# A change to a kernel

A Trainium2 kernel in raw Bass. Each change is traced through the code before it is run; then its result is given, and at the end why.

## The inputs

From the reference program:

~~~python
D_MODEL = 1024
BATCH = 1
SEQ = 512
DEPTH = 1
CHUNK = 64
N_PREV_CHUNKS = 8
HEAD_DIM = 64
N_HEADS_A = 8
REL_CLIP = 128
N_HEADS_B = 8
N_KV_B = 2
N_IDX_HEADS = 8
IDX_DIM = 64
TOPK_MAX = 256
Q_BLOCK = 128
ROPE_THETA = 500000.0
ROT_DIM = HEAD_DIM // 4
D_FF = 2816
EPS = 1e-6
WIDTH_A = N_HEADS_A * HEAD_DIM
WIDTH_B = N_HEADS_B * HEAD_DIM
WIDTH_KV_B = N_KV_B * HEAD_DIM
SPLIT_SIZES = (WIDTH_A, WIDTH_A, WIDTH_A,
               WIDTH_B, WIDTH_KV_B, WIDTH_KV_B,
               N_IDX_HEADS * IDX_DIM, IDX_DIM,
               N_IDX_HEADS,
               D_MODEL, D_MODEL)
D_IN = sum(SPLIT_SIZES)
N_MIXERS = 2
SB_HEADS = 16
SB_HEAD_DIM = D_MODEL // SB_HEADS
LRU_WIDTH = D_MODEL
LRU_BLOCKS = 16
LRU_BLOCK_W = LRU_WIDTH // LRU_BLOCKS
LRU_C = 8.0
CONV_W = 4
NORM_EPS = 1e-6
_drawn_inputs = setup_inputs
def setup_inputs(seed=0):
    out = dict(first_inputs(seed))
    for name, value in second_inputs(seed + 1).items():
        if name != "x":
            out[name + "_2"] = value
    return out
def setup_inputs(seed=0):
    import zlib
    import numpy as np
    out = dict(_drawn_inputs(seed))
    spreads = {}
    factors = {'n1_g': 4.362,
     'n2_g': 4.548,
     'rel_bias': 4.402,
     'n3_g': 6.512,
     'l0_ff1_norm_2': 6.249,
     'l0_mix_norm_2': 4.459,
     'l0_sb_q_norm_2': 8.0,
     'l0_sb_k_norm_2': 8.0,
     'l0_ff2_norm_2': 8.0}
    for name, (base, spread) in spreads.items():
        noise = np.random.default_rng([zlib.crc32(name.encode()), seed]).standard_normal(out[name].shape)
        drawn = base * np.exp(spread * noise) if base else spread * noise
        out[name] = __import__('jax').numpy.asarray(drawn.astype(out[name].dtype))
    for name, factor in factors.items():
        out[name] = (out[name] * factor).astype(out[name].dtype)
    return out
~~~

## The kernel

This version passes the check below. Parts that the changes do not touch are left out, as marked.

~~~python
from contextlib import ExitStack
import numpy as np
import concourse.bass as bass
from concourse import mybir
F32, F32R, BF16 = mybir.dt.float32, mybir.dt.float32r, mybir.dt.bfloat16
ACT, ALU = mybir.ActivationFunctionType, mybir.AluOpType
P = 128
TOK = 512
D = 1024
DT = D // P
FT = 2816 // P
QT = TOK // P
HD = 64
HEADS = 8
SB_HEADS = 16
CHUNK = 64
TOPK = min(256, TOK // 4)
EPS = 1e-6
NSLOT = 4
AHEAD = 2
UK = 8
DOWN = [(0, 8), (8, 16), (16, FT)]
UP_UNITS, DOWN_UNITS = 2 * FT, len(DOWN) * DT
PROJ_UNITS, GATE_UNITS, QKV_UNITS, OUT_UNITS = 23, 3 * DT, 3 * DT, DT
FFN_UNITS = UP_UNITS + DOWN_UNITS
U_FFN1 = 0
U_PROJ = U_FFN1 + FFN_UNITS
U_GATE = U_PROJ + PROJ_UNITS
U_OUT = U_GATE + GATE_UNITS
U_FFN2 = U_OUT + OUT_UNITS
U_FFN3 = U_FFN2 + FFN_UNITS
U_QKV = U_FFN3 + FFN_UNITS
U_SBO = U_QKV + QKV_UNITS
U_FFN4 = U_SBO + OUT_UNITS
UNITS = U_FFN4 + FFN_UNITS
FFN_BASE = [U_FFN1, U_FFN2, U_FFN3, U_FFN4]
FFN_RES, MIX_RES = [0, 2, 3, 5], [1, 4]
S_START, S_FFN1, S_MIX1, S_FINAL, S_FFN3, S_MIX2 = range(6)
T_START, T_FFN1, T_MIX1, T_FINAL, T_FFN3, T_MIX2 = range(6)
G_FINAL = 6
FFN_STAT = [S_START, S_MIX1, S_FINAL, S_MIX2]
FFN_INPUT = [T_START, T_MIX1, T_FINAL, T_MIX2]
KI, QI, KB, VB, QB, QA, KA, VA = range(8)
PROJ = [(KI, 0)] + [(what, t) for what in (QI, QA, KA, VA) for t in range(4)] + [
    (KB, 0), (VB, 0), (QB, 0), (QB, 1), (QB, 2), (QB, 3)]
PROJ_ALONE = 17
ROPE = [n for n, (what, _) in enumerate(PROJ) if what in (KI, QI, KB, QB)]
VALUES = [n for n, (what, _) in enumerate(PROJ) if what in (VA, VB)]
QUERY = (QI, QB, QA)
INDEX = [(i, h) for i in range(1, QT) for h in range(HEADS)]
INDEX_FROM, INDEX_EACH = 6, 3
ROUNDS = TOPK // 8
TOP_FROM, TOP_EACH = 8, 4
STEPS = [(br, i, h) for br in range(2) for i in range(QT) for h in range(HEADS)]
HALF = len(STEPS) // 2
GROUPS = 2 * QT
VALUE_BUFFER = (2, 0, 2, 0, 0)
LAST_STEP = len(STEPS) + 3
BETWEEN = len(PROJ) - PROJ_ALONE + 2 * DT
PROJ_STEPS = HALF - 2
def filled(m):
    if m < 0:
        return 0
    first = (len(PROJ) - PROJ_ALONE) * UK
    if m < PROJ_STEPS:
        return first * (m + 1) // PROJ_STEPS
    return first + 2 * DT * UK * (m + 1 - PROJ_STEPS) // (LAST_STEP + 1 - PROJ_STEPS)
STARTS = [next(m for m in range(LAST_STEP + 1) if filled(m) > UK * n) for n in range(BETWEEN)]
ENDS = [next(m for m in range(LAST_STEP + 1) if filled(m) >= UK * (n + 1)) for n in range(BETWEEN)]
FILL = [(10, 2), (10, 2)]
FAR = -1e30
OUTSIDE = -3.0e38
TAKEN = -3.2e38
TAKEN_BELOW = -3.1e38
def program(nc, weights, consts, consts_b, ropes, rel, gain_cols, head_gains, x, out):
    with ExitStack() as ctx:
        build(nc, ctx, weights, consts, consts_b, ropes, rel, gain_cols, head_gains, x, out)
def build(nc, ctx, weights, consts, consts_b, ropes, rel, gain_cols, head_gains, x, out):
    size = {F32: 4, F32R: 4, BF16: 2}
    fixed = [(nc.sbuf_base + 63) // 64 * 64]
    def place(name, shape, dt=F32, where=fixed):
        tensor = nc.alloc_sbuf_tensor_at(name, shape, dt, offset=where[0])
        where[0] += (int(np.prod(shape[1:])) * size[dt] + 31) // 32 * 32
        assert where[0] <= nc.sbuf_usable_end
        return tensor
# ... lines 86 to 96 left out
    X = place("x_sb", [P, DT, TOK])
    xn_hi = place("xn_hi", [P, DT, TOK], F32R)
    xn_lo = place("xn_lo", [P, DT, TOK], F32R)
    raw = [place(f"raw{s}", [P, UK, P]) for s in range(NSLOT)]
    w_hi = [place(f"w_hi{s}", [P, UK, P], F32R) for s in range(NSLOT)]
    w_lo = [place(f"w_lo{s}", [P, UK, P], F32R) for s in range(NSLOT)]
    rstd = place("rstd", [P, TOK])
    ssq = place("ssq", [P, TOK])
# ... lines 105 to 109 left out
    at = [region]
# ... lines 111 to 113 left out
    at = [region]
    first_squares = place("first_squares", [P, DT, TOK], F32, at)
    to_round = place("to_round", [P, 3, P], F32, at)
    at = [region]
# ... lines 118 to 135 left out
    at = [region]
    gates = place("gates", [P, 2 * DT, TOK], F32, at)
    at = [region + 12 * TOK * 4]
    m_hi = place("m_hi", [P, DT, TOK], F32R, at)
    m_lo = place("m_lo", [P, DT, TOK], F32R, at)
    def gate(j):
        return gates[:, (j + 12) % 16, :]
    width = [TOK - P * j for j in range(QT)]
    col = [0, width[0], width[0] + width[1] + width[3], width[0] + width[1]]
    SBW = sum(width)
    at = [region]
# ... lines 147 to 152 left out
    sp = [place(f"sp_{part}", [P, SBW], F32R, at) for part in ("hi", "lo")]
# ... lines 154 to 156 left out
    at = [region + 2 * FT * TOK * 4 + 2 * TOK * 4]
    qk_sq += [[place(f"k_sq_{part}", [P, TOK], F32R, at) for part in ("hi", "lo")]]
    PS = ctx.enter_context(nc.psum_tensor("ps", [P, 8, TOK], F32))
# ... lines 160 to 172 left out
    S = {name: ctx.enter_context(nc.semaphore(name)) for name in names}
    raw_landed = [ctx.enter_context(nc.semaphore(f"raw_landed{s}")) for s in range(NSLOT)]
    x_landed = [ctx.enter_context(nc.semaphore(f"x_landed{k}")) for k in range(DT)]
    def evacuated_1(n):
        what, t = PROJ[n]
        if n in ROPE:
            return S["rope_scaled"], ROPE.index(n) + 1
        if n in VALUES:
            return S["v_made"], VALUES.index(n) + 1
        return S["plain_made"], 1 + t + 4 * (what == KA)
    def evacuated_between(n):
        if n < len(PROJ) - PROJ_ALONE:
            return evacuated_1(PROJ_ALONE + n)
        return S["gate_in"], n + PROJ_ALONE - len(PROJ) + 1
    def unit_between(n):
        return U_PROJ + PROJ_ALONE + n
    def evacuated_2(n):
        t, c = divmod(n, 3)
        return (S["sv_made"], t + 1) if c == 2 else (S["qk_made"], 2 * t + c + 1)
    block = ctx.enter_context(nc.Block())
    @block.sync
    def _(sp):
        def load(u, s):
            sp.dma_start(raw[s][:, :, :], weights[u]).then_inc(raw_landed[s], 16)
        def load_next(turn, s):
            sp.wait_ge(S["lo_done"], NSLOT * turn + (s + 1 - NSLOT))
            load(NSLOT * turn + s, s)
        load(0, 0)
        sp.dma_start(gains[:, :, :], gain_cols).then_inc(S["gains_in"], 16)
        for k in range(DT):
            sp.dma_start(X[:, k, :], x[:, k, :]).then_inc(x_landed[k], 16)
            if k == 5:
                load(1, 1)
        load(2, 2)
        sp.dma_start(const[:, :, :], consts[:, 0:3]).then_inc(S["consts_in"], 16)
        sp.dma_start(to_round[:, :, :], consts[:, 3:6]).then_inc(S["to_round_in"], 16)
        sp.dma_start(const_b[:, :, :], consts_b).then_inc(S["consts_in"], 16)
        load(3, 3)
        sp.dma_start(head_gain[:, 0:2], head_gains).then_inc(S["head_gains_in"], 16)
        with sp.Fori(1, UNITS // NSLOT) as it:
            for s in range(NSLOT):
# ... lines 214 to 216 left out
        for n in range(DT):
            sp.wait_ge(S["x_updated"], DT * FFN_RES[3] + n + 1)
            sp.dma_start(out[:, n, :], X[:, n, :]).then_inc(S["stored"], 16)
        sp.wait_ge(S["stored"], 16 * DT)
    @block.gpsimd
    def _(pool):
        def rest(turn, s):
            pool.wait_ge(S["hi_done"], NSLOT * turn + (s + 1))
            nc.gpsimd.tensor_tensor(w_lo[s][:, :, :], raw[s][:, :, :], w_hi[s][:, :, :].bitcast(F32),
                                    ALU.subtract).then_inc(S["lo_done"], 1)
        with pool.Fori(0, UNITS // NSLOT) as it:
            for s in range(NSLOT):
                rest(it, s)
        for s in range(UNITS % NSLOT):
            rest(UNITS // NSLOT, s)
    @block.tensor
    def _(pe):
        def unit(u, s, outs, tiles, before=None, start=True, stop=True, part=None):
            k0, k1 = part or (0, len(tiles))
            if k0 == 0:
# ... lines 237 to 250 left out
        def mean_square(stat):
            pe.wait_ge(S["ssq_done"], DT * (stat + 1))
            pe.matmul(PS[:, mean_bank(stat), :], mean_all, ssq[:, :], start=True, stop=True)\
              .then_inc(S["ms_done"], 1)
        def first_unit_waits(t, stat):
            def before(k):
                if k == DT - 1 and stat != S_START:
                    mean_square(stat)
                    if stat == S_FINAL:
                        pe.wait_ge(S["ssq2_done"], DT)
                        pe.matmul(PS[:, 5, :], mean_all, scratch[:, 0, :], start=True, stop=True)\
                          .then_inc(S["ms2_done"], 1)
                pe.wait_ge(S["xn_lo_done"], DT * t + k + 1)
            return before
        def ffn_up(n):
            def tile(F, j, before=None):
                u = FFN_BASE[n] + 2 * F
                for g in range(2):
                    unit(u + g, (FFN_BASE[n] + 2 * j + g) % NSLOT, [2 * j + g] * UK, xn, before if g == 0 else None)
            if n:
                pe.wait_ge(S["x_updated"], DT * FFN_RES[n])
            def first_mean(k):
                if k == 1:
                    pe.wait_ge(S["consts_in"], 32)
                    mean_square(S_START)
            tile(0, 0, first_unit_waits(FFN_INPUT[n], FFN_STAT[n]))
            tile(1, 1, first_mean if n == 0 else None)
            with pe.Fori(1, FT // 2) as it:
                for j in range(2):
                    pe.wait_ge(S["h_made"], 2 * it + (FT * n + j - 1))
                    tile(2 * it + j, j)
        def residual(u0, kinds, tiles, ready, freed, freed0):
            def body(it):
                for j in range(4):
                    pe.wait_ge(freed, 4 * it + (freed0 + j - 3))
                    for c, (k0, k1) in enumerate(kinds):
                        n_u = 4 * len(kinds)
                        at_unit = j * len(kinds) + c
                        unit(n_u * it + (u0 + at_unit), (u0 + at_unit) % NSLOT, [j] * (k1 - k0), tiles[k0:k1],
                             (lambda k, k0=k0: ready(k0 + k)) if j == 0 else None,
                             start=(c == 0), stop=(c == len(kinds) - 1))
            with pe.Fori(0, 2) as it:
                body(it)
        def ffn_down(n):
            def ready(k):
                if k == 0:
                    pe.wait_ge(S["h_lo_done"], FT * n + FT - 1)
                if k == FT - 1:
                    pe.wait_ge(S["h_lo_done"], FT * n + FT)
            pe.wait_ge(S["h_made"], FT * n + FT - 1)
            freed, freed0 = (S["x_updated"], DT * FFN_RES[n]) if n else (S["ssq_done"], DT * S_FFN1)
            residual(FFN_BASE[n] + UP_UNITS, DOWN,
                     [(h_hi[:, k, :], h_lo[:, k, :]) for k in range(FT)], ready, freed, freed0)
# ... lines 304 to 355 left out
        def between(m):
            for g in range(filled(m - 1), filled(m)):
                n, k = divmod(g, UK)
                u = unit_between(n)
                if k == 0 and n >= 2:
                    pe.wait_ge(*evacuated_between(n - 2))
                unit(u, u % NSLOT, [2 + n % 2] * UK, xn, part=(k, k + 1))
# ... lines 363 to 414 left out
        def merge():
            pe.wait_ge(S["o_lo_done"], GROUPS - 1)
            def last_group(k):
                if k == 4:
                    pe.wait_ge(S["o_lo_done"], GROUPS)
            o = [(o_hi[br][:, k, :], o_lo[br][:, k, :]) for br in range(2) for k in range(4)]
            for n in range(DT):
                b, u = 4 * (n % 2), U_GATE + 2 * DT + n
                if n >= 2:
                    pe.wait_ge(S["merged"], n - 1)
                unit(u, u % NSLOT, [b] * 4 + [b + 1] * 4, o, last_group if n == 0 else None)
        def mixer_out_1():
            pe.wait_ge(S["gate_in"], 2 * DT)
            pe.wait_ge(S["merged"], DT - 1)
            residual(U_OUT, [(0, DT)], [(m_hi[:, k, :], m_lo[:, k, :]) for k in range(DT)],
                     lambda k: pe.wait_ge(S["m_lo_done"], k + 1), S["x_updated"], DT * MIX_RES[0])
        def project(k0, k1):
            for g in range(k0, k1):
                n, k = divmod(g, UK)
                if k == 0 and n >= 2:
                    pe.wait_ge(*evacuated_2(n - 2))
                unit(U_QKV + n, (U_QKV + n) % NSLOT, [4 + n % 2] * UK, xn,
                     first_unit_waits(T_FFN3, S_FFN3) if n == 0 else None, part=(k, k + 1))
        def head_mean_square(t, c):
            pe.wait_ge(S["qk_sq_split"], 2 * t + c + 1)
            if t == 0 and c == 0:
                pe.wait_ge(S["rms_done"], S_FFN3 + 1)
            if t and c == 0:
                pe.wait_ge(S["sv_split"], t)
            if t and c == 1:
                pe.wait_ge(S["qk_ln"], 2 * t)
            pe.matmul(PS[:, 6 + c, :], mean_head_r, qk_sq[c][0][:, :], start=True, stop=False)
            pe.matmul(PS[:, 6 + c, :], mean_head_r, qk_sq[c][1][:, :], start=False, stop=True)\
              .then_inc(S["qk_ms"], 1)
        def turn_values(t):
            pe.wait_ge(S["sv_made"], t + 1)
            pe.wait_ge(S["qk_ln"], 2 * t + 1)
            for i in range(QT):
                last = pe.transpose(PS[:, 6, P * i:P * (i + 1)], scratch[:, 6, P * i:P * (i + 1)], ident)
            last.then_inc(S["sv_turned"], 1)
        def three(out, a, b, start):
            pe.matmul(out, a[0], b[0], start=start, stop=False, skip_group_check=True)
            pe.matmul(out, a[0], b[1], start=False, stop=False, skip_group_check=True)
            return pe.matmul(out, a[1], b[0], start=False, stop=True, skip_group_check=True)
        def stick_scores(h):
            r, b = HD * (h % 2), h // 2 % 2
            pe.wait_ge(S["qk_split"], 2 * (h // 2) + 2)
            if h:
                pe.wait_ge(S["w_done"], h)
            for j in range(QT):
                three(ps_flat[:, col[j]:col[j] + width[j]],
                      [k[r:r + HD, b, P * j:P * (j + 1)] for k in sb_k],
                      [q[r:r + HD, b, P * j:TOK] for q in sb_q], j < 3)
            for j in (0, 2):
                pe.matmul(ps_flat[:, col[j]:col[j] + P], ident_b, far_b,
                          start=False, stop=True, skip_group_check=True)
            apart = col[3] - col[1]
            two = ps_flat[:, col[1]:col[1] + 2 * apart].rearrange("p (b n) -> p b n", n=apart)[:, :, 0:P]
            pe.matmul(two, ident_b, far_b.unsqueeze(1).broadcast_to([P, 2, P]),
                      start=False, stop=True, skip_group_check=True).then_inc(S["z_done"], 1)
        def cumulate(h):
            pe.wait_ge(S["sp_split"], h + 1)
            for j in range(QT):
                for k in range(j, QT):
                    to = col[j] + P * (k - j)
                    for part in sp:
                        last = pe.matmul(ps_flat[:, to:to + width[k]], (minus_upto_r if k == j else minus_ones_r),
                                         part[:, col[k]:col[k] + width[k]],
                                         start=False, stop=True, skip_group_check=True)
            last.then_inc(S["cum_done"], 1)
        def weigh(h):
            pe.wait_ge(S["w_split"], h + 1)
            pe.wait_ge(S["sv_split"], h // 2 + 1)
            if h:
                pe.wait_ge(S["so_lo_done"], h)
            for j in range(QT):
                last = three(PS[:, 3, P * j:TOK], [v[:, h // 2 % 2, j, :] for v in sb_v],
                             [w[:, col[j]:col[j] + width[j]] for w in sb_w], j == 0)
            last.then_inc(S["sb_pv"], 1)
        so = [(so_hi[:, k, :], so_lo[:, k, :]) for k in range(DT)]
        def out_part(n, k0, k1):
            unit(U_SBO + n, (U_SBO + n) % NSLOT, [(n + 4) % 8] * DT, so,
                 lambda k: pe.wait_ge(S["so_lo_done"], 2 * k + 2), part=(k0, k1))
        def mixer_2():
            pairs = SB_HEADS // 2
            pe.wait_ge(S["x_updated"], DT * (FFN_RES[2] + 1))
            project(0, 2 * UK + 3)
            head_mean_square(0, 0)
            project(2 * UK + 3, 2 * UK + 5)
            head_mean_square(0, 1)
            project(2 * UK + 5, 3 * UK)
            for h in range(SB_HEADS):
                t, odd = divmod(h, 2)
                at = (3 * (t + 1)) * UK + 12 * odd
                before, behind = FILL[odd]
                stick_scores(h)
                if t + 1 < pairs:
                    if odd:
                        project(at, at + before)
                    else:
                        project(at, at + 2)
                        turn_values(t)
                        project(at + 2, at + before)
                else:
                    if not odd:
                        turn_values(t)
                    if h == SB_HEADS - 2:
                        pe.wait_ge(*evacuated_2(3 * pairs - 1))
                    if h == SB_HEADS - 1:
                        pe.wait_ge(S["sv_split"], pairs)
                    out_part(2 * odd, 0, pairs - 2)
                    out_part(2 * odd + 1, 0, 3)
                if h:
                    weigh(h - 1)
                if odd and t + 1 < pairs:
                    head_mean_square(t + 1, 1)
                cumulate(h)
                if t + 1 < pairs:
                    project(at + before, at + before + behind)
                    if not odd:
                        head_mean_square(t + 1, 0)
                else:
                    out_part(2 * odd + 1, 3, pairs - 2)
            for n in range(2):
                out_part(n, pairs - 2, pairs - 1)
            weigh(SB_HEADS - 1)
            for n in range(2, 4):
                out_part(n, pairs - 2, pairs - 1)
            for n in range(4):
                out_part(n, pairs - 1, pairs)
            for n in range(4, DT):
                out_part(n, 0, DT)
        ffn_up(0)
        ffn_down(0)
        projection_1()
        attention_1()
        merge()
# ... lines 552 to 560 left out
    def _(act):
        def copy(dst, src):
            return nc.scalar.activation(dst, src, ACT.Copy)
        def round_weights(u, s, turn):
            act.wait_ge(raw_landed[s], 16 * turn + 16)
            if not (isinstance(u, int) and u < NSLOT):
                act.wait_ge(S["unit_done"], u + (1 - NSLOT))
            copy(w_hi[s][:, :, :], raw[s][:, :, :]).then_inc(S["hi_done"], 1)
        def ahead(u):
            if u + AHEAD < UNITS:
                round_weights(u + AHEAD, (u + AHEAD) % NSLOT, (u + AHEAD) // NSLOT)
        def ahead_in_loop(it, per, u0, j):
            v = u0 + j + AHEAD
            round_weights(per * it + v, v % NSLOT, (per // NSLOT) * it + v // NSLOT)
        def root_mean_square(stat):
            act.wait_ge(S["ms_done"], stat + 1)
            nc.scalar.activation(scratch[:, 6, :], PS[:, mean_bank(stat), :], ACT.Sqrt, bias=eps_col[:, 0:1])\
              .then_inc(S["rms_done"], 1)
            if stat == S_FINAL:
                act.wait_ge(S["m2_scaled"], 1)
                nc.scalar.activation(scratch[:, 5, :], scratch[:, 4, :], ACT.Sqrt, bias=eps_col[:, 0:1])\
                  .then_inc(S["rms2_done"], 1)
        def first_square(k):
            nc.scalar.activation(first_squares[:, k, :], X[:, k, :], ACT.Square).then_inc(S["sq_done"], 1)
        def square(k, b, stat, n_before):
            if not isinstance(n_before, int) or n_before >= 2:
                act.wait_ge(S["ssq_done"], n_before + (DT * stat - 1))
            nc.scalar.activation(scratch[:, 4 + b, :], X[:, k, :], ACT.Square).then_inc(S["sq_done"], 1)
            if stat == S_FINAL:
                act.wait_ge(S["ssq2_done"], n_before)
                nc.scalar.activation(scratch[:, 1, :], X[:, k, :], ACT.Square,
                                     scale=gains[:, G_FINAL, bass.ds(k, 1)]).then_inc(S["sq2_done"], 1)
        def round_input(k, t):
            nc.scalar.activation(xn_hi[:, k, :], X[:, k, :], ACT.Copy, scale=gains[:, t, bass.ds(k, 1)])\
              .then_inc(S["xn_hi_done"], 1)
        def ffn_up(n):
            def tile(F, j, first=False):
                u = FFN_BASE[n] + 2 * F if isinstance(F, int) else None
                if first:
# ... lines 600 to 620 left out
        def residual(u0, per, r, t, stat):
            with act.Fori(0, 2) as it:
                for j in range(4):
                    for c in range(per):
                        ahead_in_loop(it, 4 * per, u0, j * per + c)
                    tail(4 * it + j, j % 2, r, t, stat)
        def tail(k, b, r, t, stat):
            act.wait_ge(S["x_updated"], k + (DT * r + 1))
            square(k, b, stat, k)
            round_input(k, t)
# ... lines 631 to 650 left out
        def copy_values(n):
            if n not in VALUES:
                return
            v = VALUES.index(n)
            act.wait_ge(S["v_turned"], v + 1)
            dst = vb[:, :, :] if v == 4 else va[:, :, P * v:P * (v + 1)]
            copy(dst, PS[:, 7, :].rearrange("p (i n) -> p i n", i=QT)).then_inc(S["v_copied"], 1)
        def attention_1():
            for m in range(LAST_STEP + 1):
# ... lines 660 to 679 left out
                if m % HEADS == 3 and m > HEADS:
                    g = m // HEADS - 1
                    br, i = g // QT, g % QT
                    act.wait_ge(S["o_turned"], g + 1)
                    copy(o_hi[br][:, :, P * i:P * (i + 1)], PS[:, g % 2, :].rearrange("p (c n) -> p c n", c=4))\
                        .then_inc(S["o_hi_done"], 1)
                if m - 3 in ENDS and ENDS.index(m - 3) < len(PROJ) - PROJ_ALONE:
                    copy_values(PROJ_ALONE + ENDS.index(m - 3))
        def merge():
            def sigmoids(n):
                for j in (2 * n, 2 * n + 1):
                    act.wait_ge(S["gate_in"], j + 1)
                    nc.scalar.activation(gate(j), gate(j), ACT.Sigmoid).then_inc(S["gate_sig"], 1)
            sigmoids(0)
            for n in range(DT):
                ahead(U_GATE + 2 * DT + n)
                if n + 1 < DT:
                    sigmoids(n + 1)
                act.wait_ge(S["merged"], n + 1)
                copy(m_hi[:, n, :], scratch[:, 5 + n % 2, :]).then_inc(S["m_hi_done"], 1)
        def mixer_2():
            pairs = SB_HEADS // 2
            def head_square(t, c):
                act.wait_ge(S["qk_made"], 2 * t + c + 1)
                nc.scalar.activation(scratch[:, 4 + c, :], scratch[:, c, :], ACT.Square)\
                  .then_inc(S["qk_sq_done"], 1)
                if t:
                    act.wait_ge(S["qk_ms"], 2 * t + c - 1)
                act.wait_ge(S["qk_sq_done"], 2 * t + c + 1)
                copy(qk_sq[c][0][:, :], scratch[:, 4 + c, :]).then_inc(S["qk_sq_hi"], 1)
            def head_rms(t, c):
                act.wait_ge(S["qk_ms"], 2 * t + c + 1)
                nc.scalar.activation(scratch[:, 4 + c, :], PS[:, 6 + c, :], ACT.Ln, bias=eps_col[:, 0:1])\
                  .then_inc(S["qk_ln"], 1)
                act.wait_ge(S["qk_ln"], 2 * t + c + 1)
                nc.scalar.activation(scratch[:, 4 + c, :], scratch[:, 4 + c, :], ACT.Exp, scale=-0.5)\
                  .then_inc(S["qk_inv"], 1)
            def round_values(t):
                act.wait_ge(S["sv_turned"], t + 1)
                copy(sb_v[0][:, t % 2, :, :], PS[:, 6, :].rearrange("p (i n) -> p i n", i=QT))\
                    .then_inc(S["sv_hi"], 1)
            def round_out(h):
                r = HD * (h % 2)
                act.wait_ge(S["sb_pv"], h + 1)
                copy(so_hi[r:r + HD, h // 2, :], PS[r:r + HD, 3, :]).then_inc(S["so_hi_done"], 1)
            ahead(U_QKV)
            root_mean_square(S_FFN3)
            ahead(U_QKV + 1)
            act.preload_act_table_set("natural_log_exp_and_others")
            head_square(0, 0)
            head_square(0, 1)
            ahead(U_QKV + 2)
            head_rms(0, 0)
            head_rms(0, 1)
            for h in range(SB_HEADS):
                t, odd = divmod(h, 2)
                act.wait_ge(S["z_done"], h + 1)
                if h:
                    act.wait_ge(S["w_split"], h)
                nc.scalar.activation(sb_e[:, :], ps_flat[:, 0:SBW], ACT.Abs).then_inc(S["abs_done"], 1)
                act.wait_ge(S["abs_done"], h + 1)
                nc.scalar.activation(sb_e[:, :], sb_e[:, :], ACT.Exp, scale=-1.0).then_inc(S["e_done"], 1)
                act.wait_ge(S["e_done"], h + 1)
                nc.scalar.activation(sb_e[:, :], sb_e[:, :], ACT.Ln, bias=one_col[:, 0:1]).then_inc(S["l_done"], 1)
                if not odd:
                    round_values(t)
                    if t + 1 < pairs:
                        ahead(U_QKV + 3 * (t + 1))
                        ahead(U_QKV + 3 * (t + 1) + 1)
                        head_square(t + 1, 0)
                    else:
                        ahead(U_SBO)
                        ahead(U_SBO + 1)
                elif t + 1 < pairs:
                    head_square(t + 1, 1)
                    ahead(U_QKV + 3 * (t + 1) + 2)
                if h:
                    round_out(h - 1)
                if odd and t + 1 < pairs:
                    head_rms(t + 1, 1)
                act.wait_ge(S["cum_done"], h + 1)
                nc.scalar.activation(sb_e[:, :], ps_flat[:, 0:SBW], ACT.Exp).then_inc(S["w_done"], 1)
                if not odd and t + 1 < pairs:
                    head_rms(t + 1, 0)
            round_out(SB_HEADS - 1)
            for k in range(DT):
                if k + 2 < DT:
                    ahead(U_SBO + k + 2)
                tail(k, k % 2, MIX_RES[1], T_MIX2, S_MIX2)
        round_weights(0, 0, 0)
        for k in range(DT):
            act.wait_ge(x_landed[k], 16)
            if k == 0:
                act.wait_ge(S["gains_in"], 16)
# ... lines 774 to 791 left out
        for u in range(FFN_BASE[3] + UP_UNITS, UNITS):
            ahead(u)
    @block.vector
    def _(dve):
        def multiply(dst, p, q):
            return nc.vector.tensor_tensor(dst, p, q, ALU.mult)
        def scale_two(dst, p, scalar, q):
            return nc.vector.scalar_tensor_tensor(dst, p, scalar, q, ALU.mult, ALU.mult)
        def reciprocal_rms(stat):
            dve.wait_ge(S["rms_done"], stat + 1)
            nc.vector.reciprocal(rstd[:, :], scratch[:, 6, :]).then_inc(S["rstd_ready"], 1)
            dve.wait_ge(S["rstd_ready"], stat + 1)
        def zero_ssq(stat):
            nc.vector.memset(ssq[:, :], 0.0).then_inc(S["ssq_zeroed"], 1)
            dve.wait_ge(S["ssq_zeroed"], stat + 1)
        def tail(k, b, t, stat):
            add_square(k, scratch[:, 4 + b, :], stat)
            split_input(k, t)
        def add_square(k, squares, stat):
            dve.wait_ge(S["sq_done"], k + (DT * stat + 1))
            if not (isinstance(k, int) and k + stat == 0):
                dve.wait_ge(S["ssq_done"], k + DT * stat)
            nc.vector.tensor_tensor(ssq[:, :], ssq[:, :], squares, ALU.add).then_inc(S["ssq_done"], 1)
            if stat == S_FINAL:
                dve.wait_ge(S["sq2_done"], k + 1)
                nc.vector.tensor_tensor(scratch[:, 0, :], scratch[:, 0, :], scratch[:, 1, :], ALU.add)\
                    .then_inc(S["ssq2_done"], 1)
        def split_input(k, t):
            dve.wait_ge(S["xn_hi_done"], k + (DT * t + 1))
            nc.vector.scalar_tensor_tensor(xn_lo[:, k, :], X[:, k, :], gains[:, t, bass.ds(k, 1)],
                                           xn_hi[:, k, :].bitcast(F32), ALU.mult, ALU.subtract)\
                .then_inc(S["xn_lo_done"], 1)
        def ffn_up(n):
            def tile(F, j):
                u, f = 2 * F + FFN_BASE[n], F + FT * n
                dve.wait_ge(S["unit_done"], u + 1)
                multiply(scratch[:, j, :], PS[:, 2 * j, :], rstd[:, :]).then_inc(S["gate_scaled"], 1)
                dve.wait_ge(S["unit_done"], u + 2)
                multiply(scratch[:, 2 + j, :], PS[:, 2 * j + 1, :], rstd[:, :]).then_inc(S["up_scaled"], 1)
                dve.wait_ge(S["silu_done"], f + 1)
                dve.wait_ge(S["up_scaled"], f + 1)
                multiply(scratch[:, 2 + j, :], scratch[:, 2 + j, :], scratch[:, j, :]).then_inc(S["h_made"], 1)
                dve.wait_ge(S["h_hi_done"], f + 1)
                nc.vector.tensor_tensor(h_lo[:, F, :], scratch[:, 2 + j, :], h_hi[:, F, :].bitcast(F32),
                                        ALU.subtract).then_inc(S["h_lo_done"], 1)
# ... lines 837 to 863 left out
        def residual(u0, per, factor, r, t, stat):
            if stat is not None:
                zero_ssq(stat)
            if stat == S_FINAL:
                nc.vector.memset(scratch[:, 0, :], 0.0).then_inc(S["ssq2_zeroed"], 1)
                dve.wait_ge(S["ssq2_zeroed"], 1)
            with dve.Fori(0, 2) as it:
                for j in range(4):
                    update(4 * it + j, j, 4 * per * it + (u0 + per * (j + 1)), factor, r, t, stat, j % 2)
        def update(k, bank, units, factor, r, t, stat, b):
            dve.wait_ge(S["unit_done"], units)
            nc.vector.scalar_tensor_tensor(X[:, k, :], PS[:, bank, :], factor, X[:, k, :],
                                           ALU.mult, ALU.add).then_inc(S["x_updated"], 1)
            if stat is not None:
                dve.wait_ge(S["x_updated"], k + (DT * r + 1))
                tail(k, b, t, stat)
        def evacuate(dst, bank, factor):
            if factor == 1.0:
                return multiply(dst, PS[:, bank, :], rstd[:, :])
            return scale_two(dst, PS[:, bank, :], factor, rstd[:, :])
# ... lines 884 to 904 left out
        def rope_rows(n):
            return slice(0, HD if PROJ[n][0] == KI else P)
        def rope_out(n):
            what, t = PROJ[n]
            return {KI: ki[0:HD, :], QI: qi[:, t, :], KB: kb[:, :], QB: qb[:, t, :]}[what]
        def finish_rope(n):
            if n not in ROPE:
                return
            k = ROPE.index(n)
            rows = rope_rows(n)
            dve.wait_ge(S["swap_done"], k + 1)
            multiply(scratch[rows, 6, :], PS[rows, 7, :], rope[rows, 1, :]).then_inc(S["rope_sined"], 1)
            dve.wait_ge(S["rope_sined"], k + 1)
            nc.vector.tensor_tensor(rope_out(n), rope_out(n), scratch[rows, 6, :], ALU.add)\
                .then_inc(S["rope_added"], 1)
# ... lines 920 to 942 left out
        def add_index(m):
            i, h = INDEX[m]
            W = P * (i + 1)
# ... lines 946 to 972 left out
        def attention_1():
            taken = TOP_EACH * (PROJ_ALONE - 1 - TOP_FROM)
            for m in range(LAST_STEP + 2):
                if m < len(STEPS):
                    br, i, h = STEPS[m]
                    W = P * (i + 1)
# ... lines 979 to 1034 left out
        def mixer_2():
            pairs = SB_HEADS // 2
            def make(t, c):
                n = 3 * t + c
                dve.wait_ge(S["unit_done"], U_QKV + n + 1)
                if c == 2:
                    if t:
                        dve.wait_ge(S["sv_turned"], t)
                    evacuate(scratch[:, 6, :], 4 + n % 2, 1.0).then_inc(S["sv_made"], 1)
                else:
                    evacuate(scratch[:, c, :], 4 + n % 2, 1.0).then_inc(S["qk_made"], 1)
            def split_squares(t, c):
                dve.wait_ge(S["qk_sq_hi"], 2 * t + c + 1)
                nc.vector.tensor_tensor(qk_sq[c][1][:, :], scratch[:, 4 + c, :], qk_sq[c][0][:, :].bitcast(F32),
                                        ALU.subtract).then_inc(S["qk_sq_split"], 1)
            def head_norm(t, c):
                dve.wait_ge(S["qk_inv"], 2 * t + c + 1)
                hi, lo = (part[:, t % 2, :] for part in (sb_q, sb_k)[c])
                full = scratch[:, c, :]
                scale_two(full, full, head_gain[:, 2 + c:3 + c], scratch[:, 4 + c, :])\
                    .then_inc(S["qk_normed"], 1)
                dve.wait_ge(S["qk_normed"], 2 * t + c + 1)
                nc.vector.tensor_copy(hi, full).then_inc(S["qk_hi"], 1)
                dve.wait_ge(S["qk_hi"], 2 * t + c + 1)
                nc.vector.tensor_tensor(lo, full, hi.bitcast(F32), ALU.subtract).then_inc(S["qk_split"], 1)
            def split_values(t):
                dve.wait_ge(S["sv_hi"], t + 1)
                hi, lo = (part[:, t % 2, :, :] for part in sb_v)
                nc.vector.tensor_tensor(lo, PS[:, 6, :].rearrange("p (i n) -> p i n", i=QT), hi.bitcast(F32),
                                        ALU.subtract).then_inc(S["sv_split"], 1)
            def split_out(h):
                r = HD * (h % 2)
                dve.wait_ge(S["so_hi_done"], h + 1)
                nc.vector.tensor_tensor(so_lo[r:r + HD, h // 2, :], PS[r:r + HD, 3, :],
                                        so_hi[r:r + HD, h // 2, :].bitcast(F32), ALU.subtract)\
                    .then_inc(S["so_lo_done"], 1)
            reciprocal_rms(S_FFN3)
            dve.wait_ge(S["cols_ready"], 3)
            make(0, 0)
            make(0, 1)
            split_squares(0, 0)
            split_squares(0, 1)
            head_norm(0, 0)
            head_norm(0, 1)
            make(0, 2)
            zero_ssq(S_MIX2)
            for h in range(SB_HEADS):
                t, odd = divmod(h, 2)
                if odd and t + 1 < pairs:
                    make(t + 1, 1)
                dve.wait_ge(S["l_done"], h + 1)
                nc.vector.scalar_tensor_tensor(sb_e[:, :], ps_flat[:, 0:SBW], 0.0, sb_e[:, :], ALU.max, ALU.add)\
                    .then_inc(S["sp_done"], 1)
                if odd and t + 1 < pairs:
                    split_squares(t + 1, 1)
                dve.wait_ge(S["sp_done"], h + 1)
                if h:
                    dve.wait_ge(S["cum_done"], h)
                nc.vector.tensor_copy(sp[0][:, :], sb_e[:, :]).then_inc(S["sp_hi_done"], 1)
                dve.wait_ge(S["sp_hi_done"], h + 1)
                nc.vector.tensor_tensor(sp[1][:, :], sb_e[:, :], sp[0][:, :].bitcast(F32), ALU.subtract)\
                    .then_inc(S["sp_split"], 1)
                if not odd:
                    split_values(t)
                if not odd and t + 1 < pairs:
                    make(t + 1, 0)
                    split_squares(t + 1, 0)
                if h:
                    split_out(h - 1)
                if odd and t + 1 < pairs:
                    head_norm(t + 1, 1)
                dve.wait_ge(S["w_done"], h + 1)
                if h:
                    dve.wait_ge(S["sb_pv"], h)
                nc.vector.tensor_copy(sb_w[0][:, :], sb_e[:, :]).then_inc(S["w_hi_done"], 1)
                dve.wait_ge(S["w_hi_done"], h + 1)
                nc.vector.tensor_tensor(sb_w[1][:, :], sb_e[:, :], sb_w[0][:, :].bitcast(F32), ALU.subtract)\
                    .then_inc(S["w_split"], 1)
                if t + 1 < pairs:
                    if odd:
                        make(t + 1, 2)
                    else:
                        head_norm(t + 1, 0)
            split_out(SB_HEADS - 1)
            for k in range(DT):
                update(k, (k + 4) % 8, U_SBO + k + 1, 1.0, MIX_RES[1], T_MIX2, S_MIX2, k % 2)
        nc.vector.memset(eps_col[:, :], EPS).then_inc(S["cols_ready"], 1)
        nc.vector.memset(one_col[:, :], 1.0).then_inc(S["cols_ready"], 1)
        zero_ssq(S_START)
        dve.wait_ge(S["gains_in"], 16)
        for k in range(DT):
            split_input(k, T_START)
# ... lines 1127 to 1140 left out
        ffn_up(1)
        residual(FFN_BASE[1] + UP_UNITS, len(DOWN), 0.5, FFN_RES[1], T_FINAL, S_FINAL)
        ffn_up(2)
        residual(FFN_BASE[2] + UP_UNITS, len(DOWN), 0.5, FFN_RES[2], T_FFN3, S_FFN3)
        mixer_2()
        ffn_up(3)
        residual(FFN_BASE[3] + UP_UNITS, len(DOWN), 0.5, FFN_RES[3], None, None)
def mean_bank(stat):
    return 7 if stat == S_FFN3 else 4
def index_steps(n):
    first = INDEX_EACH * (n - INDEX_FROM)
    return range(max(first, 0), max(min(first + INDEX_EACH, len(INDEX)), 0))
def _units(w, width=P):
    k, n = w.shape
    return w.reshape(k // P, P, n // P, P).transpose(2, 1, 0, 3)
def _ffn_units(w_in, w_out):
    up = _units(w_in).reshape(2, FT, P, UK, P).transpose(1, 0, 2, 3, 4).reshape(UP_UNITS, P, UK, P)
    down = np.pad(_units(w_out), ((0, 0), (0, 0), (0, len(DOWN) * UK - FT), (0, 0)))
    down = down.reshape(DT, P, len(DOWN), UK, P).transpose(0, 2, 1, 3, 4).reshape(DOWN_UNITS, P, UK, P)
    return [up, down]
def _mixer_units(w_in, w_a, w_b, w_out):
    width = HEADS * HD
    cut = np.cumsum([width, width, width, width, 2 * HD, 2 * HD, width, HD, HEADS, D])
    qa, ka, va, qb, kb, vb, qi, ki, wi, ga, gb = np.split(w_in, cut, axis=1)
    qb = qb.reshape(D, 2, 4, HD).transpose(0, 2, 1, 3).reshape(D, width)
    ki = np.pad(np.concatenate([ki, wi], axis=1), ((0, 0), (0, P - HD - HEADS)))
    proj = [_units(np.ascontiguousarray(w)) for w in (ki, qi, qa, ka, va, kb, vb, qb)]
    both = np.concatenate([_units(w_a), _units(w_b)], axis=2)
    gate = np.stack([_units(np.ascontiguousarray(ga)), _units(np.ascontiguousarray(gb))], axis=1)
    return proj + [gate.reshape(2 * DT, P, UK, P), both, _units(w_out)]
def _constants():
    rows, cols = np.arange(P)[:, None], np.arange(P)[None, :]
# ... lines 1173 to 1188 left out
def kernel(**inputs):
# ... lines 1190 to 1196 left out
    streams += _ffn_units(i["l0_ff1_w_in_2"], i["l0_ff1_w_out_2"])
    qkv = _units(i["l0_sb_w_qkv_2"]).reshape(3, DT, P, UK, P).transpose(1, 0, 2, 3, 4)
    streams += [qkv.reshape(QKV_UNITS, P, UK, P), _units(i["l0_sb_w_o_2"])]
    streams += _ffn_units(i["l0_ff2_w_in_2"], i["l0_ff2_w_out_2"])
    gain = np.stack([i["n1_g"][0], i["n2_g"][0], i["n3_g"][0], i["l0_ff1_norm_2"], i["l0_mix_norm_2"],
# ... lines 1202 to 1217 left out
    args = [nc.dram_tensor(name, v.shape, mybir.dt.from_np(v.dtype), kind="ExternalInput").ap()
            for name, v in arrays.items()]
    args.append(nc.dram_tensor("out_t", (P, DT, TOK), F32, kind="ExternalOutput").ap())
# ... lines 1221 to 1225 left out
~~~

## The check

Each version is built for the chip and then run in the instruction-level simulator with its race detector on. The run must end, and the outputs must be finite and agree with the reference within bounds. A version can fail by a data race, a semaphore race, a deadlock, NaN or inf, wrong values, a read of memory that it has not written, or a refusal by the build. The simulator fills memory that was never written with NaN and refuses most reads of bytes that still belong to an earlier tile.

## Change 1, to the kernel above

~~~diff
--- before.py
+++ after.py
@@ -67,7 +67,6 @@
     return first + 2 * DT * UK * (m + 1 - PROJ_STEPS) // (LAST_STEP + 1 - PROJ_STEPS)
 STARTS = [next(m for m in range(LAST_STEP + 1) if filled(m) > UK * n) for n in range(BETWEEN)]
 ENDS = [next(m for m in range(LAST_STEP + 1) if filled(m) >= UK * (n + 1)) for n in range(BETWEEN)]
-FILL = [(10, 2), (10, 2)]
 FAR = -1e30
 OUTSIDE = -3.0e38
 TAKEN = -3.2e38
@@ -473,11 +472,11 @@
             pe.matmul(two, ident_b, far_b.unsqueeze(1).broadcast_to([P, 2, P]),
                       start=False, stop=True, skip_group_check=True).then_inc(S["z_done"], 1)
         def cumulate(h):
-            pe.wait_ge(S["sp_split"], h + 1)
-            for j in range(QT):
-                for k in range(j, QT):
-                    to = col[j] + P * (k - j)
-                    for part in sp:
+            for part, ready in ((sp[0], S["sp_hi_done"]), (sp[1], S["sp_split"])):
+                pe.wait_ge(ready, h + 1)
+                for j in range(QT):
+                    for k in range(j, QT):
+                        to = col[j] + P * (k - j)
                         last = pe.matmul(ps_flat[:, to:to + width[k]], (minus_upto_r if k == j else minus_ones_r),
                                          part[:, col[k]:col[k] + width[k]],
                                          start=False, stop=True, skip_group_check=True)
@@ -502,44 +501,47 @@
             head_mean_square(0, 0)
             project(2 * UK + 3, 2 * UK + 5)
             head_mean_square(0, 1)
-            project(2 * UK + 5, 3 * UK)
+            project(2 * UK + 5, 3 * UK + 6)
             for h in range(SB_HEADS):
                 t, odd = divmod(h, 2)
-                at = (3 * (t + 1)) * UK + 12 * odd
-                before, behind = FILL[odd]
+                at = 3 * (t + 1) * UK
+                more = t + 1 < pairs
                 stick_scores(h)
-                if t + 1 < pairs:
-                    if odd:
-                        project(at, at + before)
+                if not odd:
+                    if more:
+                        project(at + 6, at + 8)
+                    turn_values(t)
+                    if more:
+                        project(at + 8, at + 16)
                     else:
-                        project(at, at + 2)
-                        turn_values(t)
-                        project(at + 2, at + before)
+                        pe.wait_ge(*evacuated_2(3 * pairs - 1))
+                        out_part(1, 0, pairs - 2)
+                        out_part(2, 0, 4)
+                elif t + 2 < pairs:
+                    project(at + 18, at + 28)
+                elif more:
+                    project(at + 18, at + 24)
+                    out_part(0, 0, 4)
                 else:
-                    if not odd:
-                        turn_values(t)
-                    if h == SB_HEADS - 2:
-                        pe.wait_ge(*evacuated_2(3 * pairs - 1))
-                    if h == SB_HEADS - 1:
-                        pe.wait_ge(S["sv_split"], pairs)
-                    out_part(2 * odd, 0, pairs - 2)
-                    out_part(2 * odd + 1, 0, 3)
+                    pe.wait_ge(S["sv_split"], pairs)
+                    out_part(3, 0, pairs - 2)
+                    out_part(0, pairs - 2, pairs - 1)
                 if h:
                     weigh(h - 1)
-                if odd and t + 1 < pairs:
+                cumulate(h)
+                if not odd and more:
+                    head_mean_square(t + 1, 0)
+                    project(at + 16, at + 18)
                     head_mean_square(t + 1, 1)
-                cumulate(h)
-                if t + 1 < pairs:
-                    project(at + before, at + before + behind)
-                    if not odd:
-                        head_mean_square(t + 1, 0)
-                else:
-                    out_part(2 * odd + 1, 3, pairs - 2)
-            for n in range(2):
+                elif not odd:
+                    out_part(2, 4, pairs - 2)
+                elif t + 2 < pairs:
+                    project(at + 28, at + 30)
+                elif more:
+                    out_part(0, 4, pairs - 2)
+            for n in range(1, 4):
                 out_part(n, pairs - 2, pairs - 1)
             weigh(SB_HEADS - 1)
-            for n in range(2, 4):
-                out_part(n, pairs - 2, pairs - 1)
             for n in range(4):
                 out_part(n, pairs - 1, pairs)
             for n in range(4, DT):
@@ -731,8 +733,10 @@
             ahead(U_QKV + 2)
             head_rms(0, 0)
             head_rms(0, 1)
+            ahead(U_QKV + 3)
             for h in range(SB_HEADS):
                 t, odd = divmod(h, 2)
+                more = t + 1 < pairs
                 act.wait_ge(S["z_done"], h + 1)
                 if h:
                     act.wait_ge(S["w_split"], h)
@@ -742,25 +746,21 @@
                 act.wait_ge(S["e_done"], h + 1)
                 nc.scalar.activation(sb_e[:, :], sb_e[:, :], ACT.Ln, bias=one_col[:, 0:1]).then_inc(S["l_done"], 1)
                 if not odd:
+                    if more:
+                        head_square(t + 1, 0)
                     round_values(t)
-                    if t + 1 < pairs:
-                        ahead(U_QKV + 3 * (t + 1))
-                        ahead(U_QKV + 3 * (t + 1) + 1)
-                        head_square(t + 1, 0)
-                    else:
-                        ahead(U_SBO)
-                        ahead(U_SBO + 1)
-                elif t + 1 < pairs:
-                    head_square(t + 1, 1)
-                    ahead(U_QKV + 3 * (t + 1) + 2)
+                elif more:
+                    head_rms(t + 1, 1)
                 if h:
                     round_out(h - 1)
-                if odd and t + 1 < pairs:
-                    head_rms(t + 1, 1)
+                if not odd and more:
+                    head_square(t + 1, 1)
                 act.wait_ge(S["cum_done"], h + 1)
                 nc.scalar.activation(sb_e[:, :], ps_flat[:, 0:SBW], ACT.Exp).then_inc(S["w_done"], 1)
-                if not odd and t + 1 < pairs:
+                if not odd and more:
                     head_rms(t + 1, 0)
+                for n in rounded_behind(h):
+                    ahead(U_QKV + n - AHEAD)
             round_out(SB_HEADS - 1)
             for k in range(DT):
                 if k + 2 < DT:
@@ -1080,13 +1080,12 @@
             zero_ssq(S_MIX2)
             for h in range(SB_HEADS):
                 t, odd = divmod(h, 2)
-                if odd and t + 1 < pairs:
-                    make(t + 1, 1)
+                more = t + 1 < pairs
+                if not odd and more:
+                    make(t + 1, 0)
                 dve.wait_ge(S["l_done"], h + 1)
                 nc.vector.scalar_tensor_tensor(sb_e[:, :], ps_flat[:, 0:SBW], 0.0, sb_e[:, :], ALU.max, ALU.add)\
                     .then_inc(S["sp_done"], 1)
-                if odd and t + 1 < pairs:
-                    split_squares(t + 1, 1)
                 dve.wait_ge(S["sp_done"], h + 1)
                 if h:
                     dve.wait_ge(S["cum_done"], h)
@@ -1096,12 +1095,12 @@
                     .then_inc(S["sp_split"], 1)
                 if not odd:
                     split_values(t)
-                if not odd and t + 1 < pairs:
-                    make(t + 1, 0)
-                    split_squares(t + 1, 0)
-                if h:
-                    split_out(h - 1)
-                if odd and t + 1 < pairs:
+                    if more:
+                        split_squares(t + 1, 0)
+                        make(t + 1, 1)
+                        split_squares(t + 1, 1)
+                elif more:
+                    head_norm(t + 1, 0)
                     head_norm(t + 1, 1)
                 dve.wait_ge(S["w_done"], h + 1)
                 if h:
@@ -1110,11 +1109,10 @@
                 dve.wait_ge(S["w_hi_done"], h + 1)
                 nc.vector.tensor_tensor(sb_w[1][:, :], sb_e[:, :], sb_w[0][:, :].bitcast(F32), ALU.subtract)\
                     .then_inc(S["w_split"], 1)
-                if t + 1 < pairs:
-                    if odd:
-                        make(t + 1, 2)
-                    else:
-                        head_norm(t + 1, 0)
+                if odd and more:
+                    make(t + 1, 2)
+                if h:
+                    split_out(h - 1)
             split_out(SB_HEADS - 1)
             for k in range(DT):
                 update(k, (k + 4) % 8, U_SBO + k + 1, 1.0, MIX_RES[1], T_MIX2, S_MIX2, k % 2)
@@ -1147,6 +1145,10 @@
         residual(FFN_BASE[3] + UP_UNITS, len(DOWN), 0.5, FFN_RES[3], None, None)
 def mean_bank(stat):
     return 7 if stat == S_FFN3 else 4
+def rounded_behind(h):
+    t, odd = divmod(h, 2)
+    first = 3 * (t + 2)
+    return range(0) if h == SB_HEADS - 1 else (range(first + 1, first + 3) if odd else range(first, first + 1))
 def index_steps(n):
     first = INDEX_EACH * (n - INDEX_FROM)
     return range(max(first, 0), max(min(first + INDEX_EACH, len(INDEX)), 0))
~~~

### Trace

1. Hunks, in order.
 - `FILL` is removed.
 - `cumulate`: two passes over `sp`, gated by `sp_hi_done`, then `sp_split`; ps_flat columns, banks 0 to 2.
 - PE `mixer_2`: new `project`, `turn_values`, `head_mean_square` and `out_part` positions; banks 4 to 7 and weight slots.
 - ACT: an extra `ahead(U_QKV + 3)`; moved `head_square`, `head_rms`, `round_values`; `rounded_behind` drives the weight rounding.
 - DVE: moved `make`, `split_squares`, `head_norm`, `split_out`.
 - New helper `rounded_behind`.

2. `FILL`: all its printed uses, in PE `mixer_2`, go with it.

3. `cumulate`: can the first pass write the scores while something still reads them? ACT's Abs precedes `l_done`. DVE's max/add read of ps_flat gives `sp_done`, which DVE waits for before copying `sp[0]`. The increment `sp_hi_done` therefore follows both reads. The DVE subtraction running beside the first pass reads `sb_e` and `sp[0]`, no PSUM. Every matmul keeps `start=False`, and `last` is in the second pass, so `cum_done` still covers `sp[1]`. DVE waits `cum_done >= h` before rewriting `sp[0]`. Sound.

4. Project coverage. The preface runs k-steps 0 to 29. For h=0, at=24: 30 to 31, 32 to 39, then 40 to 41. For h=1: 42 to 51, then 52 to 53. For h=2, at=48: 54 onward. Contiguous. For h=12, at=168: 174 to 185. For h=13: 186 to 191. All 192 steps occur once.

5. Weight slots. `ahead(U_QKV + 3)` rounds unit 5 and needs unit 1 finished, which the preface does. h=0 rounds 6 (needs unit 2 finished), h=1 rounds 7 and 8 (need 3 and 4, finished at h=0), h=2 rounds 9 (needs 5, finished at h=1). h=12 rounds 24, h=13 rounds 25 and 26 (need 21 and 22, finished at h=12), h=14 rounds 27 (needs 23, finished at h=13). h=15 rounds none; the tail begins with `ahead(U_SBO + 2)`, unit 28. The sequence has no gap. PE needs 9 at h=3, after ACT's h=2, so no cycle appears.

6. Does the even step deadlock? At h=2t PE finishes unit 3t+3 and DVE `make(t+1, 0)` can run. Unit 3t+4 waits `sv_made` t+1, supplied by the previous odd step's `make(t, 2)`. ACT's first `head_square` waits that qk make. `head_square(t+1, 1)` follows `round_out(h - 1)`, which needs `weigh(h - 1)`; PE issues that before `cumulate(h)`, and it needs only `split_out(h - 2)` from the previous DVE step. Then `split_squares(t+1, 1)` releases the second mean matmuls, after `cumulate`. DVE waits for `w_done` only after that split, while ACT reaches `w_done` after `head_square`. No cycle.

7. Shared scratch and head buffers. `head_square(t+1, c)` rewrites scratch 4+c only after `qk_made`, which DVE issues after `head_norm(t, c)` of the preceding odd step. `qk_sq` hi is rewritten after the counted `qk_ms`. `head_norm(t+1, c)` fills buffer (t+1)%2, last used by `stick_scores(2t-1)`; its inverse-rms wait follows that work through `qk_ms`. These reuses are ordered.

8. Bank 6 in the ordinary even step: `turn_values(t)` writes it, ACT `round_values(t)` and DVE `split_values(t)` read it, then `head_mean_square(t+1, 0)` writes it. The last has `if t and c == 0: pe.wait_ge(S["sv_split"], t)`, called with t+1, hence `sv_split >= t+1`. That wait covers both readers, since the DVE split waits `sv_hi`. Bank 7 waits `qk_ln >= 2(t+1)`, after `head_rms(t, 1)`.

9. Moved `split_out`: it reads bank 3, while scores occupy 1280 columns, banks 0 to 2. `weigh(h)` still waits `so_lo_done >= h`, and the split belongs to DVE step h. At h=15 `out_part(0, 6, 7)` needs 14 heads, supplied by `split_out(13)` at DVE step 14. No circular wait.

10. Output parts and banks: `(n + 4) % 8` gives 4, 5, 6, 7 for n=0 to 3. For n=0 at h=13, bank 4 last held unit 22. Its evacuation is implied by h=12's `head_mean_square(7, 1)`, which waits `qk_sq_split >= 16`, downstream of `qk_made` 16. For n=1 at h=14, bank 5 held unit 23, and `pe.wait_ge(*evacuated_2(3 * pairs - 1))` waits `sv_made >= 8`. Both are closed.

11. For n=2 at h=14, what orders bank 6? PE runs `turn_values(7)`, four transposes into `PS[:, 6, ...]`, incrementing `sv_turned` to 8. Its readers are ACT `copy(sb_v[0]..., PS[:, 6, :])`, after `sv_turned >= 8`, and DVE `split_values(7)`, after `sv_hi >= 8`. PE continues with `sv_made >= 8`, `out_part(1, 0, 6)`, and then `out_part(2, 0, 4)`, whose output is also bank 6. `sv_made` reports that scratch 6 was filled before the transpose, so it says nothing about those reads.

12. Could another wait close it? `out_part(1, 0, 6)` waits for `so_lo_done` up to 12 and `out_part(2, 0, 4)` up to 8, all reached by DVE step 12. Unit 26's rounding is issued by ACT at h=13, before `round_values(7)`, so a weight wait for that unit carries no ordering either. `unit` is partly left out; its visible arguments and callback name no value semaphore. The `out_part` calls of the removed h=14 branch wrote only banks 4 and 5. `pe.wait_ge(S["sv_split"], pairs)` remains only at h=15, after `out_part(2, 0, 4)` and `out_part(2, 4, 6)`.

13. The readers also come late: ACT performs Abs, Exp and Ln over 1280 columns for h=14 before `round_values(7)`, and DVE splits `sp` before `split_values(7)`. PE needs none of those results before writing bank 6. The Trainium skill's PSUM page says engines touching the same bank and quadrant must be semaphore-guarded, and that the hardware does not arbitrate. Here one matmul group can overwrite the transposed values before or during both reads.

14. Remaining place: n=3 at h=15 uses bank 7 after the last `head_rms(7, 1)` read; PE's `stick_scores(14)` already waited `qk_split >= 16`, which follows it. Weighing the findings, the waits elsewhere form no cycle, while step 11's bank 6 write is unordered on every schedule. Corrupted values could follow, but the race comes first. Forecast: a data race on PSUM bank 6 at head step 14.

Verdict before the run: it fails with a data race (chance of passing: 4 in 100).

### Result

The version failed with a data race.

~~~text
PsumBankConflict: PSUM bank conflict (core 0): PE WRITE(ps) and the earlier Activation READ(ps) both use PSUM bank 6, partitions 0-31, and nothing orders them: the earlier instruction is Activation instruction #848 and engine PE is only synchronized with Activation instructions through #844.
Prior Instruction I-8621 : ACT Activation wait:S[sv_turned]>=8 out=[dt.float32r@sb_v_hi_104_set+512:[[1024, 128], [1, 512]]] in=[dt.float32@ps_set+3072:[[4096, 128], [1, 512]], 0, 1, 0] func=ActivationFunctionType.Copy  update:S[sv_hi]++1
Current Instruction I-5661 :  PE Matmult wait:S[so_lo_done]>=2 out=[dt.float32@ps_set+3072:[[4096, 128], [1, 512]]] in=[dt.float32r@so_hi_106_set:[[4096, 128], [1, 512]], dt.float32r@w_hi1_63_set:[[1024, 128], [1, 128]]] start_tensor_calc=True stop_tensor_calc=False tile_size=(128, 128) tile_position=(0, 0) 
~~~

## Trying a fix

Step 11 found this fault. Activation #848 (`sv_turned >= 8`) is the `round_values(7)` copy out of bank 6; the PE matmul with `so_lo_done >= 2` is the first of `out_part(2, 0, 4)`. PE must wait for `sv_split >= pairs`, which covers both readers, before that call.

~~~diff
--- before.py
+++ after.py
@@ -517,4 +517,5 @@
                         pe.wait_ge(*evacuated_2(3 * pairs - 1))
                         out_part(1, 0, pairs - 2)
+                        pe.wait_ge(S["sv_split"], pairs)
                         out_part(2, 0, 4)
                 elif t + 2 < pairs:
~~~

`split_values(7)` increments `sv_split` to 8 after waiting for `sv_hi >= 8`, so the new wait orders both bank 6 readers before the write. The risk is a cycle: these readers need `z_done` 15, `sv_turned` 8 and `cum_done` 14, all issued by PE earlier, and nothing from `weigh(13)` or `cumulate(14)`. No count or space changes. The banks 4, 5 and 7 writes look ordered; left-out lines leave a small risk of a hidden second fault. Chance of passing: 92 in 100.

The patched version passed the check.

The run confirms that ordering PE after `sv_split` >= 8 removes the race; the patched version was not run on a chip. The patch cures the fault. It gives up overlap at head step 14: `sv_split` reaches 8 only after `sp_split` reaches 15, so `cumulate(14)` can no longer start its first pass on `sp_hi_done` alone. The same wait at step 15 is now redundant and could go.

## Why change 1 failed

The rule is from the Trainium skill's PSUM page: guard by bank and quadrant, since the hardware does not arbitrate. Before the change, part 2's first write to bank 6 came at head step 15, behind `pe.wait_ge(S["sv_split"], pairs)`. The change moved that write ahead of the wait. A chip could be harmed, by collision or by overwritten values, depending on the timing.

The trace in hindsight. The forecast was right, and step 11 decided it. Step 12 rightly found no other order through the weight rounding, though it rested partly on the left-out `unit`; the message settles that doubt for the ACT read. The DVE read is not named by the message, but the same missing `sv_split` wait left it open, and the patched version orders both.

Step 6 is false where it says `weigh(h - 1)` "needs only `split_out(h - 2)`". The function also waits `w_split` >= h and, for h = 2t, `sv_split` >= t. Both come from earlier DVE steps, so its conclusion of no cycle stands.

To carry over. When matmul output groups are moved earlier into a PSUM bank that held transposes, check that PE waits for the last reader of that bank; a semaphore saying the transposes' source was filled does not order those reads.
